# A change to a kernel

A Trainium2 kernel in raw Bass. Each change is traced through the code before it is run; then its result is given, and at the end why.

## The inputs

From the reference program:

~~~python
D_MODEL = 1024
BATCH = 1
SEQ = 128
DEPTH = 2
DEC_BATCH = 1
DEC_SEQ = 512
PAST_LEN = 128
GRID_W = 64
H_A = 4
D_A = 64
H_B = 4
D_B = 128
CONV_K = 5
CHUNK = 64
H_C = 4
D_C = 128
WIN_R = 8
WIN_C = 16
N_EXPERTS = 16
D_EXPERT = 1024
EC_FACTOR = 2
Q_BLOCK = 128
ROPE_BASE = 10000.0
EPS = 1e-6
NEG = -1e30
W_A = H_A * 2 * D_A
W_B = H_B * D_B
W_C = H_C * D_C
SPLIT_SIZES = (W_A, W_A, W_A,
               W_B, W_B, W_B, W_B,
               2 * H_B, 2 * H_B,
               W_C, W_C, W_C,
               D_MODEL, D_MODEL, D_MODEL)
D_IN = 3 * W_A + 4 * W_B + 4 * H_B + 3 * W_C + 3 * D_MODEL
kernel_name = 'hybrid_diffusion_prefix_trunk_step'
_drawn_inputs = setup_inputs
def setup_inputs(seed: int = 0) -> dict:
    key = jax.random.key(seed)
    keys = iter(jax.random.split(key, 40))
    def nrm(shape, scale):
        return jax.random.normal(next(keys), shape, jnp.float32) * scale
    D = D_MODEL
    dt = jnp.exp(jax.random.uniform(next(keys), (DEPTH, 2, H_B), jnp.float32, math.log(1e-3), math.log(1e-1)))
    return {
        'x_prompt': nrm((BATCH, SEQ, D), 1.0),
        'x_sample': nrm((DEC_BATCH, DEC_SEQ, D), 1.0),
        'c': nrm((DEC_BATCH, D), 1.0),
        'cache_diff_k': nrm((DEC_BATCH, DEPTH, PAST_LEN, H_A, 2 * D_A), 1.0),
        'cache_diff_v': nrm((DEC_BATCH, DEPTH, PAST_LEN, H_A, 2 * D_A), 1.0),
        'cache_na_k': nrm((DEC_BATCH, DEPTH, PAST_LEN, H_C, D_C), 1.0),
        'cache_na_v': nrm((DEC_BATCH, DEPTH, PAST_LEN, H_C, D_C), 1.0),
        'state_delta': nrm((DEC_BATCH, DEPTH, 2, H_B, D_B, D_B), 0.1),
        'c_ctx': nrm((D,), 1.0),
        'w_ada': nrm((DEPTH, D, 6 * D), 0.5 * D ** -0.5),
        'b_ada': nrm((DEPTH, 6 * D), 0.02),
        'g_norm1': 1.0 + nrm((DEPTH, D), 0.02),
        'g_norm2': 1.0 + nrm((DEPTH, D), 0.02),
        'w_in': nrm((DEPTH, D, D_IN), D ** -0.5),
        'conv_w': nrm((DEPTH, CONV_K, 3 * W_B), CONV_K ** -0.5),
        'a_log': jnp.log(jax.random.uniform(next(keys), (DEPTH, 2, H_B), jnp.float32, 1.0, 16.0)),
        'dt_bias': jnp.log(jnp.expm1(dt)),
        'g_onorm': 1.0 + nrm((DEPTH, D_B), 0.02),
        'lam_qk': nrm((DEPTH, 4, D_A), 0.1),
        'g_subln': 1.0 + nrm((DEPTH, 2 * D_A), 0.02),
        'rpb': nrm((DEPTH, H_C, 2 * WIN_R - 1, 2 * WIN_C - 1), 0.1),
        'w_br_a': nrm((DEPTH, W_A, D), W_A ** -0.5),
        'w_br_b': nrm((DEPTH, W_B, D), W_B ** -0.5),
        'w_br_c': nrm((DEPTH, W_C, D), W_C ** -0.5),
        'w_out': nrm((DEPTH, D, D), D ** -0.5),
        'w_router': nrm((DEPTH, D, N_EXPERTS), D ** -0.5),
        'w_e_gate': nrm((DEPTH, N_EXPERTS, D, D_EXPERT), D ** -0.5),
        'w_e_up': nrm((DEPTH, N_EXPERTS, D, D_EXPERT), D ** -0.5),
        'w_e_down': nrm((DEPTH, N_EXPERTS, D_EXPERT, D), D_EXPERT ** -0.5),
        'g_final': 1.0 + nrm((D,), 0.02),
    }
def setup_inputs(seed=0):
    import zlib
    import numpy as np
    out = dict(_drawn_inputs(seed))
    spreads = {}
    factors = {'cache_na_k': 3.719,
     'cache_na_v': 3.182,
     'state_delta': 3.342,
     'g_norm2': 6.615,
     'g_onorm': 8.0,
     'g_subln': 8.0,
     'rpb': 64.0,
     'g_final': 8.555}
    for name, (base, spread) in spreads.items():
        noise = np.random.default_rng([zlib.crc32(name.encode()), seed]).standard_normal(out[name].shape)
        drawn = base * np.exp(spread * noise) if base else spread * noise
        out[name] = __import__('jax').numpy.asarray(drawn.astype(out[name].dtype))
    for name, factor in factors.items():
        out[name] = (out[name] * factor).astype(out[name].dtype)
    return out
~~~

## The kernel

This version passes the check below. Parts that the changes do not touch are left out, as marked.

~~~python
import math
from contextlib import ExitStack
import numpy as np
import concourse.bass as bass
from concourse import mybir
F32 = mybir.dt.float32
ALU = mybir.AluOpType
ACT = mybir.ActivationFunctionType
AX = mybir.AxisListType.X
P = 128
D = 1024
KD = D // P
DEPTH = 2
TS, TP = 512, 128
T = TS + TP
NT = T // P
NTS = TS // P
H = 4
BR = H * P
NE, DE = 16, 1024
SLS = 2 * TS // NE
SLP = 2 * TP // NE
SL = SLS + SLP
NPAIR = NE // 2
SLOTP = 32
NPT = NE * SLOTP // P
GRID_W = 64
GROWS = TS // GRID_W
WIN_R, WIN_C = 8, 16
CONV = 5
EPS = 1e-6
NEG = -1e30
RING = 3
PADW = T + 8
SEG = dict(qa=0, ka=512, va=1024, qb=1536, kb=2048, vb=2560, zb=3072, ab=3584,
           qc=3600, kc=4112, vc=4624, ga=5136, gb=6160, gc=7184)
V_BADA, V_G1, V_G2, V_CONV, V_GO, V_GS = 0, 48, 56, 64, 124, 125
V_ROWS = 126
UNITS_OF = dict(ada=1, fm=5, tm=5, br=5)
FILL = []
# ... lines 41 to 47 left out
SPILLED = [_f for _f in FILL if _f[0] not in ("ada", "fold")]
PLAN = [("ada", a) for a in range(4)] + [("qb", 0), ("kb", 0), ("vb", 0), ("zb", 0)]
PLAN += [_f for _f in FILL if _f[0] != "fold"]
PLAN += [("br" + b, i) for b in "abc" for i in (0, 1)] + [("wo", 0), ("wo", 1)]
def kind_of(name):
    return "ada" if name == "ada" else "tm" if name in ("va", "vc") else "br" if name.startswith("br") else "fm"
CHUNK_AT, UNIT_AT = {}, {}
# ... lines 55 to 58 left out
PRE_CHUNKS, PRE_UNITS = len(PLAN), _u
LAYER_UNITS = PRE_UNITS
MOE = []
# ... lines 62 to 68 left out
MOE_AT = {_m: _q for _q, _m in enumerate(MOE)}
NMOE = len(MOE)
LAYER_CHUNKS = PRE_CHUNKS + NMOE
FIRST_UNITS = KD + 2
SIDE_SLOTS = [(_e, _w) for _e in range(NE + 1) for _w in "dmu" if (_e < NE if _w == "u" else _e)]
PASSES = [range(0, 4), range(4, 6), range(6, 8)]
SIDE_WORK = []
# ... lines 76 to 85 left out
SIDE = [_s for _s in SIDE]
SIDE_NO = {_w: _i for _i, (_s, _w) in enumerate(SIDE)}
NGATHER = 3 * KD
XADDS = 10 + len(PASSES) * KD + 2
def side_at(slot):
    return [w for s, w in SIDE if s == slot]
def side_before(e):
    return sum(1 for s, w in SIDE if s != "rest" and s[0] < e)
assert PRE_CHUNKS % RING == 0 and NMOE % RING == 0
def moe_no(l, e, part):
    return l * NMOE + MOE_AT[e, part]
def unit_no(l, name, i=0, j=0):
    return FIRST_UNITS + l * LAYER_UNITS + UNIT_AT[name, i] + j
def chunk_no(l, name, i=0):
    return l * LAYER_CHUNKS + CHUNK_AT[name, i]
def chunk_used(c):
    l, q = c // LAYER_CHUNKS, c % LAYER_CHUNKS
    if q < PRE_CHUNKS:
        name, i = PLAN[q]
        return "unit_computed", unit_no(l, name, i) + UNITS_OF[kind_of(name)]
    return "moe_computed", l * NMOE + q - PRE_CHUNKS + 1
CST = {}
# ... lines 108 to 112 left out
CSTW = _at
def constants():
    c = np.zeros((P, CSTW), np.float32)
    def put(name, a):
        o, w = CST[name]
        c[:, o:o + w] = a.reshape(P, w)
# ... lines 119 to 144 left out
NSTAGE = 9
STAGED = [len(range(_d, 5 * len(SPILLED), NSTAGE)) for _d in range(NSTAGE)]
STEPS = (6, 3, 2, 2, 2, 2, 2, 2, 3, 2, 3, 2, 2, 2, 2, 4)
GAPS = {("l2", _j): 5 for _j in range(8)}
# ... lines 149 to 151 left out
def fill_units():
    units = []
    for name, i in FILL:
        if name == "ada":
            units.append((name, i, 0, 2))
        elif name == "fold":
            units.append((name, i, 0, 1))
        else:
            units += [(name, i, j, 8) for j in range(5)]
    return units
# ... lines 162 to 167 left out
        for _ in range(n):
# ... lines 169 to 177 left out
DRAINS = drains()
def stage_no(name, i, j):
    return 5 * SPILLED.index((name, i)) + j
GROUPS = [(0, 0), (1, 3), (0, 1), (1, 2), (0, 2), (1, 1), (0, 3), (1, 0), (0, 4), (1, 4)]
NG = len(GROUPS)
ADDS = [g in ((0, 2), (1, 1), (0, 3), (1, 0), (1, 4)) for g in GROUPS]
AUNITS = [(-1, NTS)] + [(h, qt) for h in range(H) for qt in range(NTS)]
NA = len(AUNITS)
NPV = 1 + H
class Signals(dict):
    def __init__(self, nc, ctx):
        super().__init__()
        self.nc, self.ctx = nc, ctx
    def __missing__(self, name):
        self[name] = self.ctx.enter_context(self.nc.semaphore(name))
        return self[name]
class Chain:
    def __init__(self, eng, sem):
        self.eng, self.sem, self.n = eng, sem, 0
    def mark(self, ins):
        ins.then_inc(self.sem, 1)
        self.n += 1
    def wait(self):
        self.eng.wait_ge(self.sem, self.n)
    def link(self, ins):
        self.mark(ins)
        self.wait()
def build(nc, A, O):
    with ExitStack() as ctx:
        sig = Signals(nc, ctx)
        def sb(name, words):
            return ctx.enter_context(nc.sbuf_tensor(name, [P, words], F32))
# ... lines 210 to 214 left out
        vcol = sb("vcol", V_ROWS)
        vrow = sb("vrow", P)
# ... lines 217 to 227 left out
        def C(name):
            o, w = CST[name]
            return cst[:, o:o + w]
        ident = C("ident")
        def at(off, shape):
            n = int(np.prod(shape))
            v = arena[:, off:off + n]
            if len(shape) == 2:
                v = v.rearrange("p (a b) -> p a b", a=shape[0])
            if len(shape) == 3:
                v = v.rearrange("p (a b c) -> p a b c", a=shape[0], b=shape[1])
            return v
# ... lines 240 to 246 left out
        NS = 23880
# ... lines 248 to 254 left out
        Q = [at(7680, (H, T)), xflat[:, 0:H * T].rearrange("p (h t) -> p h t", h=H)]
        K = [at(10240, (H, T)), xflat[:, H * T:2 * H * T].rearrange("p (h t) -> p h t", h=H)]
# ... lines 257 to 271 left out
        XES, XEP = at(0, (NE, KD, SLS)), at(8192, (NE, KD, SLOTP))
# ... lines 273 to 282 left out
        YP = [at(13824, (D,))] + [at(8192 + D * g, (D,)) for g in range(NPT - 1)]
        Ysc = [at(14848, (D,))] + [at(D * j, (D,)) for j in range(NPAIR - 1)]
        ST = hT[:, 0:7, :].rearrange("p k t -> p (k t)")[:, 0:NPAIR * TS].rearrange("p (j t) -> p j t", j=NPAIR)
        STP = hT[:, 7, 0:NPT * TP].rearrange("p (j t) -> p j t", j=NPT)
# ... lines 287 to 289 left out
        ps = [ctx.enter_context(nc.psum_tensor(f"unit{i}", [P, 512], F32)) for i in range(2)]
        W = [ctx.enter_context(nc.psum_tensor(f"work{i}", [P, 512], F32)) for i in range(6)]
        scr = nc.dram_tensor("rpb_scratch", [DEPTH, H * (2 * WIN_R - 1), GRID_W * (2 * GRID_W - 1)], F32).ap()
        spill = nc.dram_tensor("spill", [DEPTH, len(SPILLED), P, H * T], F32).ap()
        xspill = nc.dram_tensor("x_spill", [DEPTH, P, KD * T], F32).ap()
        RPW = 2 * GRID_W - 1
        rpt = vrow[0:H * (2 * WIN_R - 1), 0:RPW]
        def h4(ap):
            return ap[:, :].rearrange("p (h c) -> p h c", h=H)
        def tile_t(t):
            return slice(t * P, (t + 1) * P)
        GRP = ((0, slice(0, TS)), (1, slice(TS, T)))
# ... lines 302 to 316 left out
            def slot_free(c):
                if c >= RING:
                    name, value = chunk_used(c - RING)
                    sp.wait_ge(sig[name], value)
            def load(c, src, words=4096, n=512):
                slot_free(c)
                sp.dma_start(ring[:, c % RING, 0:words].rearrange("p (k n) -> p k n", n=n), src)\
                    .then_inc(sig[f"chunk{c % RING}_loaded"], 16)
            for l in range(DEPTH):
                win = A["w_in"][l].rearrange("(k p) n -> p k n", p=P)
                def load_plan(q):
                    name, i = PLAN[q]
                    c = chunk_no(l, name, i)
                    if name == "ada":
                        load(c, A["w_ada"][l].rearrange("(k p) n -> p k n", p=P)[:, :, 512 * i:512 * i + 512])
                    elif name == "wo":
                        load(c, A["w_out"][l].rearrange("(k p) n -> p k n", p=P)[:, :, 512 * i:512 * i + 512])
                    elif name.startswith("br"):
                        load(c, A["w_br_" + name[2]][l].rearrange("(k p) n -> p k n", p=P)[:, :, 512 * i:512 * i + 512],
                             2048)
                    else:
                        load(c, win[:, :, SEG[name] + 512 * i:SEG[name] + 512 * i + 512])
# ... lines 339 to 355 left out
                def spilled(name, i=0):
                    last = stage_no(name, i, 4)
                    for d in range(NSTAGE):
                        n = (last - d + NSTAGE) // NSTAGE
                        sp.wait_ge(sig[f"stage{d}_stored"], 16 * (l * STAGED[d] + n))
                def back(dst, name, i, done):
                    sp.dma_start(dst, spill[l, SPILLED.index((name, i))]).then_inc(sig[done], 16)
                def flat(x):
                    return x.rearrange("p a b -> p (a b)")
# ... lines 365 to 409 left out
        def _(pool):
            pool.dma_start(cst[:, :], A["consts"]).then_inc(sig["consts_loaded"], 16)
            for i, n in enumerate(("c", "c_ctx", "g_final")):
                src = A[n][0] if n == "c" else A[n]
                pool.dma_start(crow[8 * i:8 * i + 8, :], src.rearrange("(k p) -> k p", p=P))\
                    .then_inc(sig["cond_loaded"], 16)
            for l in range(DEPTH):
                if l:
                    pool.wait_ge(sig["x_added"], l * XADDS)
                rows = [(V_BADA, 48, A["b_ada"][l].rearrange("(m p) -> m p", p=P)),
                        (V_G1, 8, A["g_norm1"][l].rearrange("(m p) -> m p", p=P)),
                        (V_G2, 8, A["g_norm2"][l].rearrange("(m p) -> m p", p=P)),
                        (V_GO, 1, A["g_onorm"][l:l + 1, :]), (V_GS, 1, A["g_subln"][l:l + 1, :])]
                for r, n, src in rows:
                    pool.dma_start(vrow[r:r + n, :], src).then_inc(sig["vectors_loaded"], 16)
                for j in range(CONV):
                    pool.dma_start(vrow[V_CONV + 12 * j:V_CONV + 12 * j + 12, :],
                                   A["conv_w"][l, j].rearrange("(c p) -> c p", p=P)).then_inc(sig["vectors_loaded"], 16)
                pool.dma_start(al, A["a_log"][l].rearrange("d h -> (d h)").partition_broadcast(P))\
                    .then_inc(sig["small_loaded"], 16)
                pool.dma_start(dtb, A["dt_bias"][l].rearrange("d h -> (d h)").partition_broadcast(P))\
                    .then_inc(sig["small_loaded"], 16)
                pool.dma_start(lq, A["lam_qk"][l].rearrange("a d -> (a d)").partition_broadcast(P))\
                    .then_inc(sig["small_loaded"], 16)
                pool.dma_start(wab, A["w_in"][l].rearrange("(k p) n -> p k n", p=P)[:, :, SEG["ab"]:SEG["ab"] + 16])\
                    .then_inc(sig["small_loaded"], 16)
                pool.dma_start(wrt, A["w_router"][l].rearrange("(k p) n -> p k n", p=P)).then_inc(sig["small_loaded"], 16)
                for d in range(2):
                    pool.dma_start(state[d], A["state_delta"][0, l, d].rearrange("h k v -> k h v"))\
                        .then_inc(sig["state_loaded"], 16)
                pool.wait_ge(sig["qk_squared"], 2 * H * (l + 1))
                pool.wait_ge(sig["vectors_turned"], l + 1)
                pool.memset(rpt, 0.0).then_inc(sig["rpb_cleared"], 1)
                pool.wait_ge(sig["rpb_cleared"], l + 1)
                pool.dma_start(rpt[:, GRID_W - WIN_C:GRID_W + WIN_C - 1], A["rpb"][l].rearrange("h a b -> (h a) b"))\
                    .then_inc(sig["rpb_loaded"], 16)
                pool.wait_ge(sig["rpb_loaded"], 16 * (l + 1))
                pool.dma_start(scr[l].rearrange("r (c x) -> r c x", c=GRID_W),
                               rpt.unsqueeze(1).to_broadcast([H * (2 * WIN_R - 1), GRID_W, RPW]))\
                    .then_inc(sig["rpb_padded"], 16)
                pool.wait_ge(sig["delta_turned"], H * (l + 1))
                pool.wait_ge(sig["state_stored"], 32 * (l + 1))
                for i, (kk, vv) in enumerate((("cache_diff_k", "cache_diff_v"), ("cache_na_k", "cache_na_v"))):
                    pool.dma_start(ctok[i], A[kk][0, l]).then_inc(sig["cache_loaded"], 16)
                    pool.dma_start(cval[i], A[vv][0, l]).then_inc(sig["cache_loaded"], 16)
                pool.wait_ge(sig["rpb_padded"], 16 * (l + 1))
                for h in range(H):
                    b = bmt[h % 2]
                    if h == 1:
                        pool.wait_ge(sig["pv_computed"], NPV * (2 * l + 1))
                    if h >= 2:
                        pool.wait_ge(sig["bias_used"], NTS * (l * H + h - 1))
                    off = (l * H + h) * (2 * WIN_R - 1) * GRID_W * RPW + GRID_W - 1
                    src = bass.AP(scr.tensor, off, [[RPW - 1, GRID_W], [GRID_W * RPW, 2 * WIN_R - 1], [1, GRID_W]])
                    for rr in range(2):
                        pool.dma_start(b[rr * GRID_W:(rr + 1) * GRID_W, rr:rr + 2 * WIN_R - 1, :], src)\
                            .then_inc(sig[f"bias{h % 2}_loaded"], 16)
                    pool.wait_ge(sig[f"bias{h % 2}_loaded"], 32 * (l * H // 2 + h // 2 + 1))
                    b3 = b[:, 1:2 * WIN_R - 1, :]
                    pool.tensor_tensor(b3, b3, C("negm").unsqueeze(1).to_broadcast([P, 2 * WIN_R - 2, GRID_W]), ALU.add)\
                        .then_inc(sig["bias_ready"], 1)
        @block.tensor
        def _(pe):
# ... lines 473 to 475 left out
            def begin(n):
                if n >= 2:
                    pe.wait_ge(sig["unit_emptied"], n - 1)
                return ps[n % 2]
            def chunk_in(c):
                pe.wait_ge(sig[f"chunk{c % RING}_loaded"], 16 * (c // RING + 1))
                return ring[:, c % RING, :].rearrange("p (k n) -> p k n", n=512)
            def used(ins):
                ins.then_inc(sig["unit_computed"], 1)
            def project(l, name, i, src, kk=KD, wait=None):
# ... lines 486 to 488 left out
                for m in range(4):
                    for k in range(kk):
                        if wait and m == 0:
                            pe.wait_ge(*wait(k))
                        last = mm(bank[:, tile_t(m)], w[:, k, m * P:(m + 1) * P], src[:, k, TS:T],
                                  start=k == 0, stop=k == kk - 1)
                used(last)
                for m in range(4):
# ... lines 497 to 500 left out
                    used(last)
            def ada(l, a):
                w = chunk_in(chunk_no(l, "ada", a))
                big = begin(unit_no(l, "ada", a))
                cond = ccol[:, 0:16].rearrange("p (g k) -> p k g", g=2)
                for r in range(2):
                    for q in range(4):
                        last = mm(big[32 * q:32 * q + 2, :], cond[:, 2 * q + r, :], w[:, 2 * q + r, :],
                                  start=r == 0, stop=r == 1)
                    if r == 1:
                        used(last)
                    yield
            def fold(l, a):
                pe.wait_ge(sig["unit_emptied"], unit_no(l, "ada", a, 1))
                if l or a:
                    pe.wait_ge(sig["mod_ready"], 12 * l + a)
                for m in range(4):
                    last = mm(W[5][:, 2 * m:2 * m + 2], adarow[a >= 4][:, tile_t(m)], C("fold"), start=True, stop=True)
                last.then_inc(sig["ada_folded"], 1)
                yield
            def fill_rows(l, name, i):
                w = chunk_in(chunk_no(l, name, i))
                bank = begin(unit_no(l, name, i))
                for m in range(4):
                    for k in range(KD):
                        last = mm(bank[:, tile_t(m)], w[:, k, m * P:(m + 1) * P], hT[:, k, TS:T],
                                  start=k == 0, stop=k == KD - 1)
                        if m == 3 and k == KD - 1:
                            used(last)
                        if k % 4 == 3:
                            yield
                for m in range(4):
                    bank = begin(unit_no(l, name, i, 1 + m))
                    for k in range(KD):
                        last = mm(bank[:, :], w[:, k, m * P:(m + 1) * P], hT[:, k, 0:TS],
                                  start=k == 0, stop=k == KD - 1)
                        if k == KD - 1:
                            used(last)
                        yield
            def fill_tokens(l, name, i):
                w = chunk_in(chunk_no(l, name, i))
                for t in range(NT):
                    big = begin(unit_no(l, name, i, t))
                    for k in range(KD):
                        last = mm(big[:, :], hT[:, k, tile_t(t)], w[:, k, :], start=k == 0, stop=k == KD - 1)
                        if k == KD - 1:
                            used(last)
                        yield
            def filler(l):
                for name, i in FILL:
                    if name == "ada":
                        yield from ada(l, i)
                    elif name == "fold":
                        yield from fold(l, i)
                    elif kind_of(name) == "tm":
                        yield from fill_tokens(l, name, i)
                    else:
                        yield from fill_rows(l, name, i)
            def norm_sum(n, k):
                pe.wait_ge(sig["squared"], n * KD + k + 1)
                mm(W[0][:, :], ones[:, :], sqb[:, k % 2, 0:TS], start=k == 0, stop=k == KD - 1)
                mm(W[1][:, 0:TP], ones[:, :], sqb[:, k % 2, TS:T], start=k == 0, stop=k == KD - 1)\
                    .then_inc(sig["square_summed"], 1)
            pe.wait_ge(sig["consts_loaded"], 16)
            pe.wait_ge(sig["x_loaded"], 32)
            for k in range(KD):
                big = begin(k)
                for t in range(NTS):
                    last = tr(big[:, tile_t(t)], xtok[:, t, tile_t(k)], ident)
                used(last)
            for half in range(2):
                big = begin(KD + half)
                for k in range(4):
                    last = tr(big[:, tile_t(k)], xtok[:, NTS, tile_t(4 * half + k)], ident)
                used(last)
            pe.wait_ge(sig["cond_silu"], 1)
            pe.wait_ge(sig["cond_loaded"], 48)
            tr(W[0][:, 0:24], crow[0:24, :], ident[0:24, 0:24]).then_inc(sig["cond_turned"], 1)
            pe.wait_ge(sig["cond_ready"], 1)
            for l in range(DEPTH):
                pe.wait_ge(sig["vectors_loaded"], 160 * (l + 1))
                tr(W[2][:, 0:V_ROWS], vrow[0:V_ROWS, :], ident[0:V_ROWS, 0:V_ROWS]).then_inc(sig["vectors_turned"], 1)
                for a in range(4):
                    for _ in ada(l, a):
                        pass
                    if a:
                        for _ in fold(l, a - 1):
                            pass
                for _ in fold(l, 3):
                    pass
                if l == 0:
                    for k in range(KD):
                        norm_sum(0, k)
                for i, s in enumerate(("qb", "kb", "vb", "zb")):
                    project(l, s, 0, hT, wait=(lambda k: (sig["h_ready"], 2 * l * KD + k + 1)) if i == 0 else None)
                fills = filler(l)
                def fill(gap):
                    for _ in range(GAPS[gap]):
                        next(fills, None)
# ... lines 600 to 733 left out
                for h in range(H):
                    if h:
                        pe.wait_ge(sig["delta_turned"], H * l + h)
                    for t in range(NTS):
                        tr(W[0][:, tile_t(t)], otok[:, t, tile_t(h)], ident)
                    tr(W[1][:, 0:TP], otok[:, NTS, tile_t(h)], ident).then_inc(sig["o_turned"], 1)
                    fill(("o", h))
                for _ in fills:
# ... lines 742 to 856 left out
                for k in range(KD):
                    pe.wait_ge(sig["h_ready"], (2 * l + 1) * KD + k + 1)
                    mm(W[2][0:NE, :], wrt[:, k, :], hT[:, k, 0:TS], start=k == 0, stop=k == KD - 1)
                    last = mm(W[3][0:NE, 0:TP], wrt[:, k, :], hT[:, k, TS:T], start=k == 0, stop=k == KD - 1)
                last.then_inc(sig["logits_rowed"], 1)
                pe.wait_ge(sig["logits_copied"], l + 1)
                for t in range(NT):
# ... lines 864 to 866 left out
                for t in range(NTS):
                    tr(W[3][0:NE, tile_t(t)], aff[:, t, :], ident)
                tr(W[4][0:NE, 0:TP], aff[:, NTS, :], ident).then_inc(sig["aff_turned"], 1)
                for t in range(NT):
                    for half in range(2):
# ... lines 872 to 882 left out
                def spread(j):
                    n, e, cols = (SLS, 2 * j, slice(0, TS)) if j < NPAIR else (SLOTP, 4 * (j - NPAIR), slice(TS, T))
                    for bank, src in ((W[0], posm), (W[1], affK)):
                        for c in range(P // n):
                            last = mm(bank[n * c:n * c + n, 0:cols.stop - cols.start],
                                      ident[0:NE, e + c:e + c + 1].to_broadcast([NE, n]), src[0:NE, cols],
                                      start=True, stop=True)
                    last.then_inc(sig["spread_computed"], 1)
# ... lines 891 to 905 left out
                pe.wait_ge(sig["gathered"], NGATHER * l + 2 * KD)
                def scatter(bank, part, k):
                    for j in PASSES[part]:
                        last = mm(bank[:, :], Ysc[j][:, tile_t(k)], ST[:, j, :],
                                  start=j == PASSES[part][0], stop=j == PASSES[part][-1])
                    last.then_inc(sig["scatter_computed"], 1)
# ... lines 912 to 929 left out
                def side_free(n):
                    if n:
                        kind = SIDE[n - 1][1][0]
                        done = sum(1 for s, w in SIDE[:n] if w[0] == kind)
                        if kind == "scatter":
                            pe.wait_ge(sig["x_added"], XADDS * l + 10 + done)
                        elif kind == "spread":
                            pe.wait_ge(sig["spread_ready"], (NPAIR + NPT) * l + done)
                        else:
                            pe.wait_ge(sig["gathered"], NGATHER * l + 2 * KD + done)
# ... lines 940 to 970 left out
                def turn_hidden(e):
                    pe.wait_ge(sig["hid_ready"], l * NE + e + 1)
                    if l * NE + e:
                        pe.wait_ge(sig["hidT_ready"], l * NE + e)
                    side_free(side_before(e + 1))
                    for m in range(4):
                        tr(W[0][:, tile_t(m)], hid[:, tile_t(m)], ident)
                    for m in range(2):
                        last = tr(W[1][:, tile_t(m)], hidp[:, tile_t(m)], ident)
                    last.then_inc(sig["hid_turned"], 1)
                for e in range(NE + 1):
# ... lines 982 to 994 left out
                        side_work((e, "u"))
                        expert_chunk(e, "u1")
                side_work("rest")
                side_free(len(SIDE))
                pe.wait_ge(sig["left_copied"], NE * (l + 1))
                pe.wait_ge(sig["right_copied"], NE * (l + 1))
                for half in range(2):
                    for k in range(4):
                        for g in range(NPT):
                            last = mm(W[3 + half][:, tile_t(k)], YP[g][:, tile_t(4 * half + k)], STP[:, g, :],
                                      start=g == 0, stop=g == NPT - 1)
                    last.then_inc(sig["scatter_computed"], 1)
                for k in range(KD):
                    if k >= 2:
                        pe.wait_ge(sig["x_added"], XADDS * (l + 1) - KD + k - 1)
                    scatter(W[2 + 3 * (k % 2)], 2, k)
                    if k:
                        norm_sum(2 * l + 2, k - 1)
                norm_sum(2 * l + 2, KD - 1)
            pe.wait_ge(sig["h_scaled"], (2 * DEPTH + 1) * KD)
            for t in range(NT):
                for half in range(2):
                    n = 2 * t + half
                    if n >= 2:
                        pe.wait_ge(sig["y_copied"], n - 1)
                    for k in range(4):
                        last = tr(W[2 + half][:, tile_t(k)], hT[:, 4 * half + k, tile_t(t)], ident)
                    last.then_inc(sig["y_turned"], 1)
        @block.scalar
        def _(act):
# ... lines 1025 to 1030 left out
            def unit(n):
                act.wait_ge(sig["unit_computed"], n + 1)
                return ps[n % 2]
            def emptied(ins):
                ins.then_inc(sig["unit_emptied"], 1)
            def copy_context(n, dst, f=ACT.Copy):
                emptied(a_(dst, h4(unit(n)), f))
            def copy_unit(n, dst, f=ACT.Copy):
                emptied(a_(dst, unit(n)[:, :], f))
            def ada(l, a):
                n = unit_no(l, "ada", a)
                big = unit(n)
                emptied(a_(adarow[a >= 4], big[:, :], ACT.Copy))
            def fold(l, a):
                act.wait_ge(sig["ada_folded"], 12 * l + a + 1)
                a_(mod[:, 4 * a:4 * a + 4, :], W[5][:, 0:8].rearrange("p (m g) -> p m g", g=2), ACT.Copy)\
                    .then_inc(sig["mod_ready"], 1)
            def square(n, k):
                if k >= 2:
                    act.wait_ge(sig["square_summed"], n * KD + k - 1)
                a_(sqb[:, k % 2, :], xT[:, k, :], ACT.Square).then_inc(sig["squared"], 1)
            def root(n):
                act.wait_ge(sig["square_summed"], (n + 1) * KD)
                act.wait_ge(sig["consts_loaded"], 16)
                a_(rt[:, 0, 0:TS], W[0][:, :], ACT.Sqrt, bias=eps, scale=1.0 / D)
                a_(rt[:, 0, TS:T], W[1][:, 0:TP], ACT.Sqrt, bias=eps, scale=1.0 / D).then_inc(sig["rooted"], 1)
            def norm(l):
                for k in range(KD):
                    if l:
                        act.wait_ge(sig["x_added"], XADDS * l - KD + k + 1)
                    elif k == 0:
                        act.wait_ge(sig["unit_emptied"], FIRST_UNITS)
                    square(2 * l, k)
                root(2 * l)
            def shift(n, base):
                for k in range(KD):
                    act.wait_ge(sig["h_scaled"], n * KD + k + 1)
                    for g, cols in GRP:
                        last = a_(hT[:, k, cols], hT[:, k, cols], ACT.Identity, bias=mod[:, base + k, g:g + 1])
                    last.then_inc(sig["h_ready"], 1)
            act.wait_ge(sig["cond_loaded"], 48)
            a_(crow[0:16, :], crow[0:16, :], ACT.Silu).then_inc(sig["cond_silu"], 1)
            for k in range(KD):
                copy_unit(k, xT[:, k, 0:TS])
            for half in range(2):
                copy_context(KD + half, xT[:, 4 * half:4 * half + 4, TS:T])
            for l in range(DEPTH):
                for a in range(4):
                    ada(l, a)
                    fold(l, a)
                if l == 0:
                    norm(0)
                shift(2 * l, 0)
                def drain(gap):
                    for name, i, j in DRAINS[gap]:
                        if name == "fold":
                            fold(l, i)
                            continue
                        if name == "ada":
                            act.wait_ge(sig["x_moved"], 16 * (2 * l + 1))
                            ada(l, i)
                            continue
                        n = stage_no(name, i, j)
                        if n < NSTAGE:
                            act.wait_ge(sig["x_moved"], 16 * (2 * l + 1))
                        else:
                            act.wait_ge(sig[f"stage{n % NSTAGE}_stored"], 16 * (l * STAGED[n % NSTAGE] + n // NSTAGE))
                        copy_unit(unit_no(l, name, i, j), stage[n % NSTAGE])
                def conv_silu(m):
                    act.wait_ge(sig["conv_done"], 12 * l + m + 1)
                    i, h = m // H, m % H
                    a_(cT[i][:, h, 0:TS], cvt[:, m % 2, 0:TS], ACT.Silu)
                    a_(cT[i][:, h, TS:T], cvt[:, m % 2, TS + 4:T + 4], ACT.Silu).then_inc(sig["conv_silu"], 1)
# ... lines 1104 to 1234 left out
                    def copy_probs(i):
                        h, qt = AUNITS[i]
                        act.wait_ge(sig["probs_turned"], NA * nb + i + 1)
                        if h < 0:
                            a_(aT[:, NTS, :], ps[0][:, :], ACT.Copy).then_inc(sig["probs_copied"], 1)
                            return
                        if qt == 0:
                            act.wait_ge(sig["pv_computed"], NPV * nb + 1 + h)
                        a_(aT[:, 0:NTS, tile_t(qt)], h4(ps[0]), ACT.Copy).then_inc(sig["probs_copied"], 1)
                        if qt == NTS - 1:
                            act.wait_ge(sig["ctx_turned"], H * nb + h + 1)
                            a_(aT[:, NTS, :], ps[1][:, :], ACT.Copy).then_inc(sig["ctx_copied"], 1)
                    def copy_out(h):
                        act.wait_ge(sig["pv_computed"], NPV * nb + h + 2)
                        out = oaT if br == 0 else ocT
                        if h < 0:
                            a_(out[:, :, TS:T], h4(ps[1]), ACT.Copy).then_inc(sig["attn_out"], 1)
                        else:
                            a_(out[:, h, 0:TS], ps[1][:, :], ACT.Copy).then_inc(sig["attn_out"], 1)
# ... lines 1254 to 1293 left out
                def gate_units(name, i, j, half, v, gbase):
                    n = unit_no(l, name, i, j)
                    if half:
                        act.wait_ge(sig["x_added"], v)
                    bank = unit(n)
                    for k in range(4):
# ... lines 1300 to 1302 left out
                    for k in range(4):
                        emptied(a_(xtmp[:, k % 2, :], unit(n + 1 + k)[:, :], ACT.Copy,
                                   scale=mod[:, gbase + 4 * half + k, 0:1]))
                        act.wait_ge(sig["x_added"], v + 2 + k)
                        square(2 * l + 1, 4 * half + k)
                for half in range(2):
# ... lines 1309 to 1311 left out
                a_(stat[:, 95:96], eps, ACT.Exp)
                act.wait_ge(sig["logits_rowed"], l + 1)
                a_(affT[0:NE, 0:TS], W[2][0:NE, :], ACT.Copy)
                a_(affT[0:NE, TS:T], W[3][0:NE, 0:TP], ACT.Copy).then_inc(sig["logits_copied"], 1)
# ... lines 1316 to 1322 left out
                def keep_sample(n, bank, part, k):
                    act.wait_ge(sig["gather_computed"], n + 1)
                    a_(XES[:, 8 * part:8 * part + 8, k, :], bank[:, :].rearrange("p (e s) -> p e s", e=8), ACT.Copy)\
                        .then_inc(sig["gathered"], 1)
# ... lines 1327 to 1334 left out
                def side_copy(slot):
                    for name, part, k in side_at(slot):
                        if name == "gather":
                            keep_sample(NGATHER * l + 2 * KD + k, W[1], 1, k)
                        if name == "spread":
                            act.wait_ge(sig["spread_computed"], (NPAIR + NPT) * l + k + 1)
                            dst, w = (ST[:, k, :], TS) if k < NPAIR else (STP[:, k - NPAIR, :], TP)
                            a_(dst, W[1][:, 0:w], ACT.Copy).then_inc(sig["spread_copied"], 1)
                def gate_hidden(e):
                    act.wait_ge(sig["moe_computed"], moe_no(l, e, "g1") + 1)
                    if l * NE + e:
                        act.wait_ge(sig["hid_turned"], l * NE + e)
                    a_(hid, ps[0][:, :], ACT.Silu)
                    a_(hidp, W[3][:, 0:256], ACT.Silu).then_inc(sig["hid_gated"], 1)
                def copy_turned(e):
                    act.wait_ge(sig["hid_turned"], l * NE + e + 1)
                    a_(hidT, W[0][:, :].rearrange("p (m h s) -> p m h s", m=4, h=2), ACT.Copy)
                    a_(hidTp, W[1][:, 0:256].rearrange("p (m q s) -> p m q s", m=2, q=4), ACT.Copy)\
                        .then_inc(sig["hidT_ready"], 1)
                def copy_left(e):
                    act.wait_ge(sig["moe_computed"], moe_no(l, e, "d1") + 1)
                    r, rp = SLS * (e % 2), SLOTP * (e % 4)
                    a_(Ysc[e // 2][r:r + SLS, 0:512], W[2][0:SLS, :], ACT.Copy)
                    for c in range(2):
                        last = a_(YP[e // 4][rp:rp + SLOTP, 256 * c:256 * c + 256],
                                  W[5][SLOTP * c:SLOTP * c + SLOTP, 0:256], ACT.Copy)
                    last.then_inc(sig["left_copied"], 1)
# ... lines 1362 to 1384 left out
            act.wait_ge(sig["y1_stored"], 16 * (NT // 2))
            act.wait_ge(sig["new_k_stored"], 32 * DEPTH)
            act.wait_ge(sig["new_v_stored"], 32 * DEPTH)
            act.wait_ge(sig["state_stored"], 32 * DEPTH)
            act.wait_ge(sig["rpb_padded"], 16 * DEPTH)
        @block.vector
        def _(dve):
            v_ = nc.vector
            ch = Chain(dve, sig["vec_chain"])
            TT, TSC, STT = v_.tensor_tensor, v_.tensor_scalar, v_.scalar_tensor_tensor
            def cols4(x, w=P):
                return x.unsqueeze(2).to_broadcast([P, H, w])
            def heads(m):
                return m.unsqueeze(1).to_broadcast([P, H, P])
            def norm_scale(n, col):
                dve.wait_ge(sig["rooted"], n + 1)
                ch.link(v_.reciprocal(rt[:, 0, :], rt[:, 0, :]))
                for k in range(KD):
                    for g, cols in GRP:
                        last = STT(hT[:, k, cols], xT[:, k, cols], col(k, g), rt[:, 0, cols], ALU.mult, ALU.mult)
                    last.then_inc(sig["h_scaled"], 1)
            v_.memset(ones[:, :], 1.0)
            dve.wait_ge(sig["cond_turned"], 1)
            v_.tensor_copy(ccol[:, :], W[0][:, 0:24]).then_inc(sig["cond_ready"], 1)
            dve.wait_ge(sig["consts_loaded"], 16)
            for l in range(DEPTH):
                lam0 = 0.8 - 0.6 * math.exp(-0.3 * l)
                dve.wait_ge(sig["vectors_turned"], l + 1)
                ch.link(v_.tensor_copy(vcol[:, :], W[2][:, 0:V_ROWS]))
                dve.wait_ge(sig["mod_ready"], 12 * l + 4)
                ch.link(TT(mod[:, 0:16, :], mod[:, 0:16, :],
                           vcol[:, 0:16].unsqueeze(2).to_broadcast([P, 16, 2]), ALU.add))
                ch.link(STT(amod[:, 0], mod[:, 8:16, :], 1.0, vcol[:, V_G1:V_G1 + 8].unsqueeze(2).to_broadcast([P, KD, 2]),
                            ALU.add, ALU.mult))
                norm_scale(2 * l, lambda k, g: amod[:, 0, k, g:g + 1])
# ... lines 1420 to 1426 left out
                for i, s in enumerate(("qb", "kb", "vb")):
                    for h in range(H):
# ... lines 1429 to 1432 left out
                        src, dst = pre[:, (i % 2) * H + h, :], cvt[:, m % 2, :]
                        taps = [vcol[:, V_CONV + 12 * j + m:V_CONV + 12 * j + m + 1] for j in range(CONV)]
                        ch.link(TSC(dst, src[:, 0:T + 4], taps[0], None, ALU.mult))
                        for j in range(1, CONV):
# ... lines 1437 to 1464 left out
                for i, (d, t) in enumerate(GROUPS):
# ... lines 1466 to 1510 left out
                    dve.wait_ge(sig["s0_ready"], n + 1)
                    v_.tensor_copy(mx[0][:, 0:1], ident[:, 0:1]).then_inc(sig["s_ready"], 1)
                    for s in range(3):
                        dve.wait_ge(sig["tct_computed"], 3 * n + s + 1)
# ... lines 1515 to 1667 left out
                        def merge(dst, gate, prod):
                            if b == 0:
                                TT(dst, gate, prod, ALU.mult).then_inc(sig["merged_ready"], 1)
                            else:
                                ch.link(TT(prod, gate, prod, ALU.mult))
                                TT(dst, dst, prod, ALU.add).then_inc(sig["merged_ready"], 1)
# ... lines 1674 to 1680 left out
                def add_x(n, half):
                    dve.wait_ge(sig["unit_emptied"], n + 1)
                    x = xT[:, 4 * half:4 * half + 4, :]
                    TT(x[:, :, TS:T], x[:, :, TS:T], xtmpp, ALU.add).then_inc(sig["x_added"], 1)
                    for k in range(4):
                        dve.wait_ge(sig["unit_emptied"], n + 2 + k)
                        TT(x[:, k, 0:TS], x[:, k, 0:TS], xtmp[:, k % 2, :], ALU.add).then_inc(sig["x_added"], 1)
                dve.wait_ge(sig["x_moved"], 16 * (2 * l + 2))
                for half in range(2):
                    add_x(unit_no(l, "wo", half), half)
                dve.wait_ge(sig["mod2_ready"], l + 1)
                dve.wait_ge(sig["x_added"], XADDS * l + 10)
                norm_scale(2 * l + 1, lambda k, g: amod[:, 1, k, g:g + 1])
                ch.mark(v_.memset(onesr[0:NE, :], 1.0))
# ... lines 1695 to 1717 left out
                def one_hot(dst, t, e0, n, w):
                    return TT(dst.rearrange("p (e s) -> p e s", e=n), C("iota")[:, 0:w].unsqueeze(1).to_broadcast([P, n, w]),
                              post[:, t, e0:e0 + n].unsqueeze(2).to_broadcast([P, n, w]), ALU.is_equal)
# ... lines 1721 to 1726 left out
                def gate_up(e):
                    dve.wait_ge(sig["moe_computed"], moe_no(l, e, "u1") + 1)
                    dve.wait_ge(sig["hid_gated"], l * NE + e + 1)
                    TT(hid, ps[1][:, :], hid, ALU.mult)
                    TT(hidp, W[4][:, 0:256], hidp, ALU.mult).then_inc(sig["hid_ready"], 1)
                def copy_right(e):
                    dve.wait_ge(sig["moe_computed"], moe_no(l, e, "d1") + 1)
                    r, rp = SLS * (e % 2), SLOTP * (e % 4)
                    v_.tensor_copy(Ysc[e // 2][r:r + SLS, 512:1024], W[2][SLS:2 * SLS, :])
                    for c in range(2, 4):
                        last = v_.tensor_copy(YP[e // 4][rp:rp + SLOTP, 256 * c:256 * c + 256],
                                              W[5][SLOTP * c:SLOTP * c + SLOTP, 0:256])
                    last.then_inc(sig["right_copied"], 1)
                def add_scattered(n, bank, k):
                    dve.wait_ge(sig["scatter_computed"], (XADDS - 10) * l + n + 1)
                    if n >= KD:
                        dve.wait_ge(sig["x_added"], XADDS * l + 10 + (n - KD if n < 2 * KD else KD + k) + 1)
                    x = xT[:, k, 0:TS]
                    STT(x, bank[:, :], mod[:, 40 + k, 0:1], x, ALU.mult, ALU.add).then_inc(sig["x_added"], 1)
                def side_add(slot):
                    for name, part, k in side_at(slot):
                        if name == "scatter":
                            add_scattered(KD * part + k, W[1], k)
                        if name == "spread":
                            dve.wait_ge(sig["spread_copied"], (NPAIR + NPT) * l + k + 1)
                            if k < NPAIR:
                                last = STT(ST[:, k, :], W[0][:, :], C("pm64"), ST[:, k, :], ALU.is_equal, ALU.mult)
                            else:
                                last = STT(STP[:, k - NPAIR, :], W[0][:, 0:TP], C("pm32"), STP[:, k - NPAIR, :],
                                           ALU.is_equal, ALU.mult)
                            last.then_inc(sig["spread_ready"], 1)
# ... lines 1758 to 1760 left out
                        copy_right(e - 1)
                        side_add((e, "m"))
                    if e < NE:
                        side_add((e, "u"))
                        gate_up(e)
                side_add("rest")
                for half in range(2):
                    dve.wait_ge(sig["scatter_computed"], (XADDS - 10) * l + 2 * KD + half + 1)
                    for k in range(4):
                        x = xT[:, 4 * half + k, TS:T]
                        last = STT(x, W[3 + half][:, tile_t(k)], mod[:, 40 + 4 * half + k, 1:2], x, ALU.mult, ALU.add)
                    last.then_inc(sig["x_added"], 1)
                for k in range(KD):
                    add_scattered(2 * KD + 2 + k, W[2 + 3 * (k % 2)], k)
                dve.wait_ge(sig["x_added"], XADDS * (l + 1))
            norm_scale(2 * DEPTH, lambda k, g: ccol[:, 16 + k:17 + k])
_OUTS = [("y_prompt", (1, TP, D)), ("y_sample", (1, TS, D)), ("new_diff_k", (1, DEPTH, TP, H, P)),
         ("new_diff_v", (1, DEPTH, TP, H, P)), ("new_na_k", (1, DEPTH, TP, H, P)),
         ("new_na_v", (1, DEPTH, TP, H, P)), ("new_state_delta", (1, DEPTH, 2, H, P, P))]
def kernel(**inputs):
    import concourse.bacc as bacc
# ... lines 1782 to 1784 left out
    for name, a in list(inputs.items()) + [("consts", constants())]:
        a = np.ascontiguousarray(a)
        arrays[f"in_{name}"] = a
        A[name] = nc.dram_tensor(f"in_{name}", a.shape, F32, kind="ExternalInput").ap()
    for name, shape in _OUTS:
        O[name] = nc.dram_tensor(f"out_{name}", shape, F32, kind="ExternalOutput").ap()
# ... lines 1791 to 1794 left out
~~~

## The check

Each version is built for the chip and then run in the instruction-level simulator with its race detector on. The run must end, and the outputs must be finite and agree with the reference within bounds. A version can fail by a data race, a semaphore race, a deadlock, NaN or inf, wrong values, a read of memory that it has not written, or a refusal by the build. The simulator fills memory that was never written with NaN and refuses most reads of bytes that still belong to an earlier tile. The race detector takes semaphore waits and drains, with what follows from them, as order. Queue order serves between TensorE's matmuls and transposes, except in the row-tile case below; on another engine it does not order a compute instruction's write after an earlier compute instruction's read, whatever the distance. It also counts as data races, when nothing orders them, two engines on one PSUM bank and 32-partition quadrant, reads included; two matmuls from different row tiles of one tiling mode into one bank and quadrant; and two Pool instructions in which different Q7 cores both read or both write the same 16 partitions, the cores being counted from each operand's start partition. A wait on an engine's compute instruction covers its earlier compute instructions. Most reads of SBUF or PSUM bytes last written under another tensor's name are refused, padding included.

## Change 1, to the kernel above

~~~diff
--- before.py
+++ after.py
@@ -415,7 +415,7 @@
                     .then_inc(sig["cond_loaded"], 16)
             for l in range(DEPTH):
                 if l:
-                    pool.wait_ge(sig["x_added"], l * XADDS)
+                    pool.wait_ge(sig["logits_rowed"], l)
                 rows = [(V_BADA, 48, A["b_ada"][l].rearrange("(m p) -> m p", p=P)),
                         (V_G1, 8, A["g_norm1"][l].rearrange("(m p) -> m p", p=P)),
                         (V_G2, 8, A["g_norm2"][l].rearrange("(m p) -> m p", p=P)),
@@ -434,6 +434,8 @@
                 pool.dma_start(wab, A["w_in"][l].rearrange("(k p) n -> p k n", p=P)[:, :, SEG["ab"]:SEG["ab"] + 16])\
                     .then_inc(sig["small_loaded"], 16)
                 pool.dma_start(wrt, A["w_router"][l].rearrange("(k p) n -> p k n", p=P)).then_inc(sig["small_loaded"], 16)
+                if l:
+                    pool.wait_ge(sig["x_added"], l * XADDS)
                 for d in range(2):
                     pool.dma_start(state[d], A["state_delta"][0, l, d].rearrange("h k v -> k h v"))\
                         .then_inc(sig["state_loaded"], 16)
@@ -518,6 +520,15 @@
                     last = mm(W[5][:, 2 * m:2 * m + 2], adarow[a >= 4][:, tile_t(m)], C("fold"), start=True, stop=True)
                 last.then_inc(sig["ada_folded"], 1)
                 yield
+            def turn_vectors(l):
+                pe.wait_ge(sig["vectors_loaded"], 160 * (l + 1))
+                tr(W[0][:, 0:V_ROWS], vrow[0:V_ROWS, :], ident[0:V_ROWS, 0:V_ROWS]).then_inc(sig["vectors_turned"], 1)
+            def modulate(l, a):
+                for _ in ada(l, a):
+                    pass
+                if a:
+                    for _ in fold(l, a - 1):
+                        pass
             def fill_rows(l, name, i):
                 w = chunk_in(chunk_no(l, name, i))
                 bank = begin(unit_no(l, name, i))
@@ -578,17 +589,12 @@
             tr(W[0][:, 0:24], crow[0:24, :], ident[0:24, 0:24]).then_inc(sig["cond_turned"], 1)
             pe.wait_ge(sig["cond_ready"], 1)
             for l in range(DEPTH):
-                pe.wait_ge(sig["vectors_loaded"], 160 * (l + 1))
-                tr(W[2][:, 0:V_ROWS], vrow[0:V_ROWS, :], ident[0:V_ROWS, 0:V_ROWS]).then_inc(sig["vectors_turned"], 1)
-                for a in range(4):
-                    for _ in ada(l, a):
+                if l == 0:
+                    turn_vectors(0)
+                    for a in range(4):
+                        modulate(0, a)
+                    for _ in fold(0, 3):
                         pass
-                    if a:
-                        for _ in fold(l, a - 1):
-                            pass
-                for _ in fold(l, 3):
-                    pass
-                if l == 0:
                     for k in range(KD):
                         norm_sum(0, k)
                 for i, s in enumerate(("qb", "kb", "vb", "zb")):
@@ -998,6 +1004,8 @@
                 side_free(len(SIDE))
                 pe.wait_ge(sig["left_copied"], NE * (l + 1))
                 pe.wait_ge(sig["right_copied"], NE * (l + 1))
+                if l + 1 < DEPTH:
+                    turn_vectors(l + 1)
                 for half in range(2):
                     for k in range(4):
                         for g in range(NPT):
@@ -1005,12 +1013,17 @@
                                       start=g == 0, stop=g == NPT - 1)
                     last.then_inc(sig["scatter_computed"], 1)
                 for k in range(KD):
-                    if k >= 2:
+                    if k >= 1:
                         pe.wait_ge(sig["x_added"], XADDS * (l + 1) - KD + k - 1)
-                    scatter(W[2 + 3 * (k % 2)], 2, k)
+                    scatter(W[2 + 2 * (k % 2)], 2, k)
                     if k:
                         norm_sum(2 * l + 2, k - 1)
+                    if k % 2 and l + 1 < DEPTH:
+                        modulate(l + 1, k // 2)
                 norm_sum(2 * l + 2, KD - 1)
+                if l + 1 < DEPTH:
+                    for _ in fold(l + 1, 3):
+                        pass
             pe.wait_ge(sig["h_scaled"], (2 * DEPTH + 1) * KD)
             for t in range(NT):
                 for half in range(2):
@@ -1061,7 +1074,15 @@
                     elif k == 0:
                         act.wait_ge(sig["unit_emptied"], FIRST_UNITS)
                     square(2 * l, k)
+                    if l and k % 2 and l < DEPTH:
+                        modulate(l, k // 2)
+                if l and l < DEPTH:
+                    fold(l, 3)
                 root(2 * l)
+            def modulate(l, a):
+                if a:
+                    fold(l, a - 1)
+                ada(l, a)
             def shift(n, base):
                 for k in range(KD):
                     act.wait_ge(sig["h_scaled"], n * KD + k + 1)
@@ -1075,10 +1096,10 @@
             for half in range(2):
                 copy_context(KD + half, xT[:, 4 * half:4 * half + 4, TS:T])
             for l in range(DEPTH):
-                for a in range(4):
-                    ada(l, a)
-                    fold(l, a)
                 if l == 0:
+                    for a in range(4):
+                        modulate(0, a)
+                    fold(0, 3)
                     norm(0)
                 shift(2 * l, 0)
                 def drain(gap):
@@ -1403,14 +1424,17 @@
                     for g, cols in GRP:
                         last = STT(hT[:, k, cols], xT[:, k, cols], col(k, g), rt[:, 0, cols], ALU.mult, ALU.mult)
                     last.then_inc(sig["h_scaled"], 1)
+            def keep_vectors(l):
+                dve.wait_ge(sig["vectors_turned"], l + 1)
+                ch.link(v_.tensor_copy(vcol[:, :], W[0][:, 0:V_ROWS]))
             v_.memset(ones[:, :], 1.0)
             dve.wait_ge(sig["cond_turned"], 1)
             v_.tensor_copy(ccol[:, :], W[0][:, 0:24]).then_inc(sig["cond_ready"], 1)
             dve.wait_ge(sig["consts_loaded"], 16)
             for l in range(DEPTH):
                 lam0 = 0.8 - 0.6 * math.exp(-0.3 * l)
-                dve.wait_ge(sig["vectors_turned"], l + 1)
-                ch.link(v_.tensor_copy(vcol[:, :], W[2][:, 0:V_ROWS]))
+                if l == 0:
+                    keep_vectors(0)
                 dve.wait_ge(sig["mod_ready"], 12 * l + 4)
                 ch.link(TT(mod[:, 0:16, :], mod[:, 0:16, :],
                            vcol[:, 0:16].unsqueeze(2).to_broadcast([P, 16, 2]), ALU.add))
@@ -1764,6 +1788,8 @@
                         side_add((e, "u"))
                         gate_up(e)
                 side_add("rest")
+                if l + 1 < DEPTH:
+                    keep_vectors(l + 1)
                 for half in range(2):
                     dve.wait_ge(sig["scatter_computed"], (XADDS - 10) * l + 2 * KD + half + 1)
                     for k in range(4):
@@ -1771,7 +1797,7 @@
                         last = STT(x, W[3 + half][:, tile_t(k)], mod[:, 40 + 4 * half + k, 1:2], x, ALU.mult, ALU.add)
                     last.then_inc(sig["x_added"], 1)
                 for k in range(KD):
-                    add_scattered(2 * KD + 2 + k, W[2 + 3 * (k % 2)], k)
+                    add_scattered(2 * KD + 2 + k, W[2 + 2 * (k % 2)], k)
                 dve.wait_ge(sig["x_added"], XADDS * (l + 1))
             norm_scale(2 * DEPTH, lambda k, g: ccol[:, 16 + k:17 + k])
 _OUTS = [("y_prompt", (1, TP, D)), ("y_sample", (1, TS, D)), ("new_diff_k", (1, DEPTH, TP, H, P)),
~~~

### Trace

**Step 1. The hunks in order.**
- Pool, top of layer: the wait before the `vrow`, `al`, `dtb`, `lq`, `wab` and `wrt` loads becomes `logits_rowed` >= l.
- Pool, before the `state` loads: the old `x_added` wait moves here.
- PE helpers: `turn_vectors` transposes `vrow` into W[0] (it was W[2]). `modulate` runs `ada`, then the preceding `fold`.
- PE layer head: turn, ada, fold and norm_sum run there only for l == 0.
- PE layer end: `turn_vectors(l + 1)` comes before the half scatters. The last pass alternates W[2]/W[4] (it was W[2]/W[5]) and waits from k >= 1. `modulate(l + 1, k // 2)` runs at odd k, and fold 3 comes at the end.
- ACT: `norm` contains modulate at odd k and fold 3, and the layer head does them only for l == 0.
- DVE: `keep_vectors` copies W[0] to `vcol`, at the head for l == 0 and after `side_add("rest")` for l + 1. The last adds read W[2]/W[4].

**Step 2. Do the early Pool loads overwrite live bytes?** With l = 1 the wait is `logits_rowed` >= 1. That increment sits on the last router matmul, which reads `wrt`, so all `wrt` reads are finished. `wab` is read by earlier PE work. The router matmuls wait for `h_ready` (2l+1)*KD+k+1, which ACT raises after DVE's `h_scaled`, so earlier ACT and DVE reads of `al`, `dtb` and `lq` are covered. `vrow` shares bytes with `rpt`. Its DMA into `scr` was awaited through `rpb_padded` >= 16 on Pool in layer 0, and its transpose was awaited through `vectors_turned`. Where `al`, `wab` and `wrt` lie is in omitted lines. On what is printed this closes.

**Step 3. Is the state load still held back?** `pool.wait_ge(sig["x_added"], l * XADDS)` stands directly before the `state[d]` DMAs, with the old value. For l = 1 that is 36 (10 + 24 + 2). It is unchanged.

**Step 4. Turning vectors at the end of layer 0, W[0].** Earlier readers of W[0] are ACT's `copy_turned` and DVE's spread STT. `side_free(len(SIDE))` together with `left_copied` and `right_copied` >= 16 puts PE after both. `vectors_loaded` >= 320 comes from loads needing only `logits_rowed` >= 1, which PE has already issued, so no cycle forms. The next W[0] write is `norm_sum(2, 0)` at k = 1. Just before it PE waits `x_added` >= 36 - 8 + 0 = 28. Count 28 is the second half add on DVE, issued after `keep_vectors(1)`, whose `ch.link` also waits. The copy of W[0] is therefore complete, and this later turn is ordered.

**Step 5. Turning vectors at the start, W[0].** The same question for l = 0: what holds `norm_sum(0, 0)` until DVE has read W[0]?
- PE waits `cond_ready` >= 1, then runs `turn_vectors(0)`: `tr(W[0][:, 0:V_ROWS], ...)` increments `vectors_turned` to 1.
- DVE waits `vectors_turned` >= 1 and runs `v_.tensor_copy(vcol[:, :], W[0][:, 0:V_ROWS])`, marked only on `vec_chain`. PE does not wait on that semaphore on this path.
- PE next runs modulate(0, 0..3) and fold(0, 3). Their waits are the chunk loads, `unit_emptied` (raised by ACT here) and `mod_ready` (raised by ACT's `fold`, which waits only `ada_folded`).
- PE then reaches `norm_sum(0, 0)`: `pe.wait_ge(sig["squared"], 1)` and `mm(W[0][:, :], ones[:, :], ..., start=True)`.

`squared` is raised by ACT's `square(0, 0)` after `unit_emptied` >= 10, and for k < 2 it waits on nothing else. None of those increments descends from the DVE copy. `cond_ready` is a DVE increment, but it belongs to the copy before this one. DVE's own `mod_ready` wait comes after the copy and orders nothing toward PE.

The old text turned into W[2], which norm_sum does not touch, and the next use of W[2] lay behind `h_ready`, which descends from DVE. That separation is gone. The pair is a DVE read and a TensorE write of W[0], columns 0:126, all quadrants, with no order between them. The Trainium skill's PSUM page asks for a semaphore guard per bank and quadrant, since colliding accesses raise an error and are not arbitrated. The long ada work makes an actual overlap unlikely in time, but the detector counts waits, not time.

**Step 6. The last pass on W[2]/W[4].** W[4] holds half 1. For k = 1 PE waits `x_added` >= 28, and both half reads are then done. For k = 2 it waits 29, so add 0 has left W[2]. For k = 7 it waits 34, so add 5 has left W[4]. DVE uses the same index expression. Closed.

**Step 7. Units and folds at the end of layer 0.** `ada(1, 0)` writes a `ps` bank. `left_copied` and `right_copied` for expert 15 follow `gate_hidden` on ACT and `gate_up` on DVE, so both banks are free. `fold(1, 0)` writes W[5] at k = 3, after the same waits; the scatters no longer use W[5]. ACT's order is square 1, ada 0, square 3, fold 0, ada 1, and so on. PE's order is norm_sum(2, 0), ada 0, norm_sum(2, 2), ada 1, fold 0. ACT's square 2 needs `square_summed` for k = 0, issued by PE before ada 0. Square 3 needs the sum for k = 1, issued at trip k = 2. PE's fold 1 at k = 5 needs `mod_ready` 13, from ACT's fold 0. No cycle shows up. Where `adarow[0]` lies is in omitted lines.

**Step 8. `mod` and `vcol` overwritten early.** The folds write columns 0:16, while the final adds read columns 40:48. They are disjoint. `vcol` was last read by layer work that precedes many DVE waits on `x_added`, so its rewrite is ordered on the printed lines.

**Step 9. Weighing.** The end-of-layer overlap holds together on the visible waits. The start of layer 0 does not: the `vcol` copy out of W[0] and the first `norm_sum` into W[0] are unordered whichever engine gets there first. It comes at the very beginning, ahead of any possible trouble with aliasing in omitted lines. The forecast is a data race on PSUM bank W[0].

Verdict before the run: it fails with a data race (chance of passing: 4 in 100).

### Result

The version failed with a data race.

~~~text
PsumBankConflict: PSUM bank conflict (core 0): PE WRITE(work0) and the earlier DVE READ(work0) both use PSUM bank 2, partitions 0-31, and nothing orders them: the earlier instruction is DVE instruction #3 and engine PE is only synchronized with DVE instructions through #2.
Prior Instruction I-17557 : DVE TensorCopy wait:S[vectors_turned]>=1 out=[dt.float32@vcol_set:[[126, 128], [1, 126]]] in=[dt.float32@work0_set:[[512, 128], [1, 126]]]  update:S[vec_chain]++1
Current Instruction I-1143 :  PE Matmult wait:S[squared]>=1 out=[dt.float32@work0_set:[[512, 128], [1, 512]]] in=[dt.float32@arena_set+23880:[[26880, 128], [1, 512]], dt.float32@ones_set:[[128, 128], [1, 128]]] start_tensor_calc=True stop_tensor_calc=False tile_size=(128, 128) tile_position=(0, 0) 
~~~

## Trying a fix

Step 5 found it: work0 is W[0], DVE instruction #3 is `keep_vectors(0)`'s 126-column copy, and the PE Matmult waiting `squared` >= 1 is `norm_sum(0, 0)`. Layer 0's turn needs a bank that `norm_sum` leaves alone; W[2] served before, while the later turn's W[0] is ordered.

~~~diff
--- before.py
+++ after.py
@@ -523,5 +523,6 @@
             def turn_vectors(l):
                 pe.wait_ge(sig["vectors_loaded"], 160 * (l + 1))
-                tr(W[0][:, 0:V_ROWS], vrow[0:V_ROWS, :], ident[0:V_ROWS, 0:V_ROWS]).then_inc(sig["vectors_turned"], 1)
+                tr(W[0 if l else 2][:, 0:V_ROWS], vrow[0:V_ROWS, :], ident[0:V_ROWS, 0:V_ROWS])\
+                    .then_inc(sig["vectors_turned"], 1)
             def modulate(l, a):
                 for _ in ada(l, a):
@@ -1427,5 +1428,5 @@
             def keep_vectors(l):
                 dve.wait_ge(sig["vectors_turned"], l + 1)
-                ch.link(v_.tensor_copy(vcol[:, :], W[0][:, 0:V_ROWS]))
+                ch.link(v_.tensor_copy(vcol[:, :], W[0 if l else 2][:, 0:V_ROWS]))
             v_.memset(ones[:, :], 1.0)
             dve.wait_ge(sig["cond_turned"], 1)
~~~

Layer 0 turns and copies through W[2] again, as in the passing kernel, whose next use of that bank descends from DVE through `h_ready`. Layer 1 keeps W[0], where `x_added` >= 28 comes after the copy. No count or space changes. The risk is a second fault at the end of layer 0: `adarow`, `al`, `wab` or `wrt` sharing bytes placed in left-out lines, or a left-out reader of `vcol`. The printed waits there hold. Chance of passing: 77 in 100.

The patched version passed the check.

The pass confirms that returning layer 0's turn and copy to `W[2]` cures the race, and that the later turn through `W[0]` stands; the patched version was not run on a chip. The rest of the change is kept, with no added wait. "Needs a bank that `norm_sum` leaves alone" is too strong: a PE wait on the copy would also order the pair. The forecast's doubts about left-out layout did not show; no other printed place needs mending.

## Why change 1 failed

Two engines on one PSUM bank and quadrant need an order between them, by the check and by the Trainium skill's page on PSUM. Before the change the turn used `W[2]`, which neither `norm_sum` nor `fold` touches.

On a chip the skill page says a real overlap raises an error and can corrupt reads. The four ada chunks that PE must load and multiply first make an overlap unlikely, but nothing forbids it. Not run.

The trace in hindsight. The forecast of a data race on `W[0]` was right, and step 5 decided it by following every PE wait between the turn and the first `norm_sum`. The patched version keeps the layer-end work, so its pass settles, for the check, the doubts of steps 2, 4, 6 and 7 on early loads, bank reuse and a cycle. Recounted: `x_added` 28 is 10 + 16 + 2, the waits at k = 2 and 7 are 29 and 34, and `mod_ready` 13 is layer 0's 12 folds and one more. Steps 2 and 7 leaned on left-out layout lines. Step 8 closed `vcol` loosely, on "many DVE waits", with its readers partly left out.

To carry over. When a transfer through PSUM moves to another bank, list every use of the new bank before and after the transfer at each call, the first layer included, and find a wait that orders each use on another engine. For a later use by the writing engine, that wait must descend from the reader's copy; a wait on the reader's preceding instruction does not cover it.
